# A change to a kernel

A Trainium2 kernel in Tile for eight cores. Each change is traced through the code before it is run; then its result is given, and at the end why.

## The inputs

From the reference program:

~~~python
D_MODEL = 1024
BATCH = 1
SEQ = 256
DEPTH = 2
N_META = 16
M_HEADS = 4
M_DQK = 128
M_DV = D_MODEL // M_HEADS
CHUNK = 64
PAD_FRONT = CHUNK - N_META
CONV_WIDTH = D_MODEL
CONV_K = 3
N_GROUPS = 4
EXP_PER_GROUP = 4
N_EXPERTS = N_GROUPS * EXP_PER_GROUP
TOP_K = 2
D_EXPERT = 256
EPS = 1e-6
F_BIAS = 3.0
QK_W = M_HEADS * M_DQK
V_W = M_HEADS * M_DV
IN_WIDTHS = (QK_W, QK_W, V_W, M_HEADS, M_HEADS, V_W, CONV_WIDTH, CONV_WIDTH, CONV_WIDTH, CONV_WIDTH)
IN_TOTAL = sum(IN_WIDTHS)
kernel_name = 'hybrid_mlstm_shortconv_hmoe'
_drawn_inputs = setup_float32
def setup_float32(seed: int = 0) -> dict:
    key = jax.random.key(0)
    ks = jax.random.split(key, 18)
    def nrm(k, shape, scale):
        return jax.random.normal(k, shape, jnp.float32) * scale
    b_if = jnp.concatenate([nrm(ks[4], (DEPTH, M_HEADS), 0.1),
                            F_BIAS + nrm(ks[5], (DEPTH, M_HEADS), 0.5)], axis=-1)
    return {
        'x': nrm(ks[0], (BATCH, SEQ, D_MODEL), 1.0),
        'meta_tokens': nrm(ks[1], (N_META, D_MODEL), 1.0),
        'norm_mix': 1.0 + nrm(ks[2], (DEPTH, D_MODEL), 0.05),
        'w_in': nrm(ks[3], (DEPTH, D_MODEL, IN_TOTAL), D_MODEL ** -0.5),
        'b_if': b_if,
        'conv_w': nrm(ks[6], (DEPTH, CONV_K, CONV_WIDTH), CONV_K ** -0.5),
        'mh_gain': 1.0 + nrm(ks[7], (DEPTH, V_W), 0.05),
        'w_out': nrm(ks[8], (DEPTH, D_MODEL, D_MODEL), D_MODEL ** -0.5),
        'norm_ffn': 1.0 + nrm(ks[9], (DEPTH, D_MODEL), 0.05),
        'w_group': nrm(ks[10], (DEPTH, D_MODEL, N_GROUPS), D_MODEL ** -0.5),
        'b_group': nrm(ks[11], (DEPTH, N_GROUPS), 0.01),
        'w_router': nrm(ks[12], (DEPTH, D_MODEL, N_EXPERTS), D_MODEL ** -0.5),
        'b_router': nrm(ks[13], (DEPTH, N_EXPERTS), 0.01),
        'w_gate': nrm(ks[14], (DEPTH, N_EXPERTS, D_MODEL, D_EXPERT), D_MODEL ** -0.5),
        'w_up': nrm(ks[15], (DEPTH, N_EXPERTS, D_MODEL, D_EXPERT), D_MODEL ** -0.5),
        'w_down': nrm(ks[16], (DEPTH, N_EXPERTS, D_EXPERT, D_MODEL), D_EXPERT ** -0.5),
        'norm_final': 1.0 + nrm(ks[17], (D_MODEL,), 0.05),
    }
def setup_float32(seed=0):
    import zlib
    import numpy as np
    out = dict(_drawn_inputs(seed))
    spreads = {}
    factors = {'b_router': 2.761}
    for name, (base, spread) in spreads.items():
        noise = np.random.default_rng([zlib.crc32(name.encode()), seed]).standard_normal(out[name].shape)
        drawn = base * np.exp(spread * noise) if base else spread * noise
        out[name] = jnp.asarray(drawn.astype(out[name].dtype))
    for name, factor in factors.items():
        out[name] = (out[name] * factor).astype(out[name].dtype)
    return out
def setup_inputs():
    return {k: jnp.asarray(v).astype(jnp.bfloat16) for k, v in setup_float32(0).items()}
~~~

## The kernel

This version passes the check below. Parts that the changes do not touch are left out, as marked.

~~~python
import math
from concourse import mybir
import concourse.bass as bass
F32 = mybir.dt.float32
BF = mybir.dt.bfloat16
ACT = mybir.ActivationFunctionType
ALU = mybir.AluOpType
ENG = mybir.EngineType
GROUPS = [list(range(8))]
MESH = ("core_a", "core_b", "hbm")
PAIRS = ("core_a", "core_b")
T = 272
TS = 34
KT = 8
EPS = 1e-6
STILE = [(0, 3), (3, 3), (6, 2)]
R = 3 * TS
NEG = 1.0e30
CAP = 16
# ... lines 20 to 22 left out
C_V, C_IF, C_K, C_Q = 0, 256, 258, 514
C_CX, C_CC, C_GM, C_GC, C_CB = 0, 258, 514, 770, 1026
W_COLS = 1282
# ... lines 26 to 33 left out
def flat(ap):
    return ap.rearrange("p a b -> p (a b)")
class Kern:
    def __init__(self, tc, ins, out, cpool, wpool, sb, ps):
        self.tc, self.nc, self.ins, self.out = tc, tc.nc, ins, out
        self.cpool, self.wpool, self.sb, self.ps = cpool, wpool, sb, ps
    def bank(self, name, dtype=F32):
        return self.ps.tile([128, 512 if dtype == F32 else 1024], dtype, name=name, tag="bank", bufs=8)
    def pair(self, name):
        return [self.bank(name) for _ in range(2)]
    def t(self, shape, name, dtype=F32, bufs=1, tag=None):
        return self.sb.tile(shape, dtype, name=name, tag=tag or name, bufs=bufs)
# ... lines 46 to 49 left out
    def constants(self):
        nc, c = self.nc, self.cpool
        self.ident_b = c.tile([128, 128], BF, name="ident_b")
        self.ones_b = c.tile([128, 128], BF, name="ones_b")
        self.ones_f = c.tile([128, T], F32, name="ones_f")
        self.triu = c.tile([128, T], F32, name="triu")
        self.ident_w = c.tile([128, T], F32, name="ident_w")
        self.cmask = c.tile([128, 128], F32, name="cmask")
        self.zero_f = c.tile([128, T], F32, name="zero_f")
        self.eps = c.tile([128, 3], F32, name="eps")
# ... lines 60 to 65 stand in the diff
        nc.vector.memset(self.eps[:, 1:2], math.log(256 * EPS))
# ... lines 67 to 83 stand in the diff
            self.nc.tensor.matmul(p[:], lhsT=self.ones_b[:], rhs=self.fill[:], start=True, stop=True)
    def load_x(self):
# ... lines 86 to 94 stand in the diff
        if W is None:
            W = dict(w=self.wpool.tile([128, KT, W_COLS], BF, name=f"win{l}", tag=f"win{l}"))
        w = W["w"]
        src = ins["w_in"][l].rearrange("(k p) c -> p k c", p=128)
# ... lines 99 to 107 left out
        for i in part:
            dst, off = offs[i]
            d = nc.sync.dma_start(out=w[:, :, dst:dst + 256], in_=src[:, :, bass.ds(off, 256)])
            if i == part[0] and after is not None:
                self.gate(d, after)
# ... lines 113 to 120 stand in the diff
        wif = W["wif"][:].rearrange("p k (a h) -> p k a h", a=2)
        nc.vector.tensor_copy(W["w"][:, :, C_IF:C_IF + 2].unsqueeze(3), wif[:, :, :, bass.ds(j, 1)])
        b = self.wpool.tile([128, 2], F32, name=f"bif{l}")
        bb = self.bif[:, l].rearrange("p (a h) -> p a h", a=2)
        nc.vector.tensor_copy(b[:].unsqueeze(2), bb[:, :, bass.ds(j, 1)])
        return b
# ... lines 127 to 143 stand in the diff
        return p[:, 0:n]
    def columns(self, rows, n, name):
        c = self.cpool.tile([128, n], F32, name=name)
        self.nc.vector.tensor_copy(c[:], self.turn_columns(rows, n))
        return c
    def load_wout(self, l, after=None):
# ... lines 150 to 156 left out
    def load_router(self, l, after=None):
        nc, ins = self.nc, self.ins
# ... lines 159 to 169 left out
        W["wr"] = self.wpool.tile([128, KT, 20], F32, name=f"wr{l}")
        nc.vector.tensor_copy(W["wr"][:], W["wr_b"][:])
# ... lines 172 to 174 left out
        wg = self.wpool.tile([128, 2, KT, 256], BF, name=f"wg{l}")
        wu = self.wpool.tile([128, 2, KT, 256], BF, name=f"wu{l}")
        wd = self.wpool.tile([128, 2, 2, 1024], BF, name=f"wd{l}")
        return dict(wg=wg, wu=wu, wd=wd)
    def load_expert(self, l, W, e, after=None):
        nc, ins = self.nc, self.ins
# ... lines 181 to 184 left out
    def load_down(self, l, W, after=None):
        nc, ins = self.nc, self.ins
        for e in range(2):
            d = nc.sync.dma_start(out=W["wd"][:, e], in_=ins["w_down"][l, e].rearrange("(f p) d -> p f d", p=128))
            if e == 0 and after is not None:
                self.gate(d, after)
# ... lines 191 to 240 stand in the diff
                for i in range(3):
# ... lines 242 to 283 stand in the diff
        nc.scalar.activation(e[:], e[:], ACT.Ln, bias=1.0)
# ... lines 285 to 299 stand in the diff
        nc.tensor.matmul(pb[0:R, 2:3], lhsT=self.ones_f[0:R, 0:R], rhs=nlf[0:R, 1:2], start=False, stop=True)
        acol, nbcol, scol = t([128, 3], "acol"), t([128, 3], "nbcol"), t([128, 3], "scol")
# ... lines 302 to 312 stand in the diff
            diag = ds[i][0:rows, s0:s0 + rows]
            nc.vector.tensor_tensor(diag, M[0:rows, s0:s0 + rows], self.cmask[0:rows, 0:rows], ALU.add)
# ... lines 315 to 332 stand in the diff
            pt = t([128, T], f"pt{i}", BF)
            nc.vector.tensor_tensor(pt[0:rows, s0:T], scs[i][0:rows, s0:T], ds[i][0:rows, s0:T], ALU.mult)
            pts.append(pt)
        acc = [self.bank("den"), self.bank("num"), self.bank("num")]
        den, num = acc[0], acc[1:]
        for i, (r0, n) in enumerate(STILE):
            s0, rows = r0 * TS, n * TS
            for j, p in enumerate(acc):
                lhs = vs[i][0:rows, (j - 1) * 128:j * 128] if j else self.ones_b[0:rows, :]
                nc.tensor.matmul(p[:, s0:T], lhsT=lhs, rhs=pts[i][0:rows, s0:T], start=(i == 0), stop=(i == 2))
        dsq = t([128, T], "dsq")
        sq = t([128, 3, T], "sq", BF)
# ... lines 345 to 354 left out
        nc.tensor.matmul(pss[:, 0:T], lhsT=self.ones_b[:], rhs=sq[:, 1, :], start=False, stop=True)
        rm = t([128, T], "rm")
        nc.scalar.activation(rm[:], pss[:, 0:T], ACT.Ln, scale=1.0 / 256, bias=self.eps[:, 2:3])
        nc.scalar.activation(rm[:], rm[:], ACT.Exp, scale=-0.5)
# ... lines 359 to 365 stand in the diff
        cx, cc = self.pair("cx"), self.pair("cc")
        for ks in (lo, hi):
# ... lines 368 to 421 stand in the diff
        with self.tc.collective(replica_groups=GROUPS, shared_outs=outs, sems=len(outs)) as cc:
            incs = [cc.remote_dma_broadcast_einops(o, i, remote_sem=s, **pattern)
                    for o, i, s in zip(outs, ins, cc.sems)]
            for o, s, inc in zip(outs, cc.sems, incs):
                cc.wait_inc(s, inc, acquire=[o])
    def out_proj(self, y, wo):
        nc = self.nc
        ya = self.t([128, 8, 4, TS], "y_all", BF)
        self.exchange([ya], [y], rearrange="R p S i t -> S p R i t")
# ... lines 431 to 436 left out
        ps = []
        for half in range(2):
            p = self.bank("po")
            for j in range(4):
                for c in range(8):
                    d = (4 * half + j) * 128
                    nc.tensor.matmul(p[:, j * TS:(j + 1) * TS], lhsT=wo[:, c, d:d + 128], rhs=ys[:, c // 2, c % 2, :],
# ... lines 444 to 520 stand in the diff
        nc, t = self.nc, self.t
        ngm = t([TS, 1], "ngm")
        nc.vector.tensor_scalar(ngm[:], gmax[:], -1.0, None, ALU.mult)
# ... lines 524 to 537 left out
        sel, den = t([TS, 16], "sel"), t([TS, 1], "rden")
# ... lines 539 to 544 left out
    def send(self, place, hn, rows=lambda: None):
        nc, t = self.nc, self.t
        P = t([TS, 4, CAP], "P", BF)
# ... lines 548 to 568 stand in the diff
        gv = gate[:].rearrange("t g (s e) -> t e g s", e=2)
        for e in range(2):
            self.nc.vector.tensor_tensor(G[:, e], both, gv[:, e].unsqueeze(3).to_broadcast([TS, 4, 2, CAP]), ALU.mult)
        return G
    def turn_slots(self, G, more=""):
# ... lines 574 to 578 left out
        nc.vector.tensor_copy(flat(GT[:]), p[:, 0:2 * TS])
        return GT
    def experts(self, xr, W, turn, zr):
        nc, t = self.nc, self.t
# ... lines 583 to 598 stand in the diff
            up(pu, W["wu"], e)
            nc.vector.tensor_tensor(flat(hid[e][:]), pu[:, 0:2 * N], flat(s[e][:]), ALU.mult)
        z = [t([128, 2, 512], f"z{e}", BF) for e in range(2)]
# ... lines 602 to 609 left out
        outs = [zr[e][:, half] for e in range(2) for half in range(2)]
        ins = [z[e][:, half] for e in range(2) for half in range(2)]
        self.exchange(outs, ins, rearrange="R (S c) d -> S (R c) d")
    def combine(self, zr, GT):
        nc = self.nc
        ps = []
        for half in range(2):
            p = self.bank("pz")
            for k in range(4):
                for e in range(2):
                    nc.tensor.matmul(p[:, k * TS:(k + 1) * TS], lhsT=zr[e][:, half, k * 128:(k + 1) * 128], rhs=GT[:, e],
# ... lines 621 to 629 stand in the diff
        gate = self.gate_weights(lg, gmax)
        nc.scalar.preload_act_table_set(SILU)
        G = self.weigh_slots(both, gate)
        full = t([1, 1], "full", mybir.dt.int32)
        box = {}
# ... lines 635 to 641 stand in the diff
        flag = nc.values_load(full[:], min_val=0, max_val=TS)
        with self.tc.If(flag > CAP):
            with self.tc.For_i(0, MORE, hint_engines=()):
                nc.vector.tensor_scalar(place[:], place[:], float(-CAP), None, ALU.add)
                both2, xr2 = self.send(place, hn)
                GT2 = self.turn_slots(self.weigh_slots(both2, gate), "x")
                nc.scalar.preload_act_table_set(SILU)
                zr2 = [t([128, 2, 512], f"zrx{e}", BF, tag=f"hn_all{e}") for e in range(2)]
                self.experts(xr2, W, lambda: None, zr2)
                ps = self.combine(zr2, GT2)
                for half in range(2):
# ... lines 653 to 670 stand in the diff
            incs = [cc.remote_dma_broadcast_einops(every[i], mine[i][:], remote_sem=cc.sems[i], repeat="R p d -> S p R d")
                    for i in range(2)]
            for i in range(2):
                cc.wait_inc(cc.sems[i], incs[i], acquire=[every[i]])
        for i in range(2):
            cols = slice(512 * i, 512 * i + 512)
            nc.sync.dma_start(out=self.out[0, 0:TS - 16, cols], in_=every[i][16:TS, 0, :])
# ... lines 678 to 701 stand in the diff
            mo[l].update(ro[l])
            ps = self.out_proj(y, wo[l])
            if l == 0:
                self.load_expert(0, mo[0], 1, after=self.last)
                self.load_down(0, mo[0])
# ... lines 707 to 726 stand in the diff
        tc.sbuf_pool(name="weights", bufs=1) as wpool,
        tc.sbuf_pool(name="work", bufs=1) as sb,
        tc.psum_pool(name="ps", bufs=8) as ps,
# ... lines 730 to 732 left out
~~~

## The check

Each version is built for the chip and then run in the instruction-level simulator with its race detector on. The run must end, and the outputs must be finite and agree with the reference within bounds. A version can fail by a data race, a semaphore race, a deadlock, NaN or inf, wrong values, a read of memory that it has not written, or a refusal by the build. The simulator fills memory that was never written with NaN and refuses most reads of bytes that still belong to an earlier tile. Tile gives a tile its slot at its first write; tiles of one tag take their slots in the order in which the code first writes them, while other ready work may be reordered; a deadlock over slots is found when the kernel is built.

## Change 1, to the kernel above

~~~diff
--- before.py
+++ after.py
@@ -60,6 +60,9 @@
         self.band = c.tile([128, 476], BF, name="band")
         self.fill = c.tile([128, 512], BF, name="fill")
         self.slot = c.tile([TS, 4, CAP], F32, name="slot")
+        nc.vector.memset(self.ones_b[:], 1.0)
+        nc.gpsimd.affine_select(out=self.ident_b[:], in_=self.ones_b[:], pattern=[[1, 128]],
+                                compare_op=ALU.is_equal, fill=0.0, base=0, channel_multiplier=-1)
         nc.vector.memset(self.fill[:], 1.0)
         nc.vector.memset(self.ones_f[:], 1.0)
         nc.vector.memset(self.eps[:, 0:1], EPS)
@@ -67,17 +70,15 @@
         nc.vector.memset(self.eps[:, 2:3], 1e-37)
         nc.gpsimd.affine_select(out=self.ident_w[:], in_=self.ones_f[:], pattern=[[1, T]],
                                 compare_op=ALU.is_equal, fill=0.0, base=0, channel_multiplier=-1)
-        nc.vector.memset(self.ones_b[:], 1.0)
         nc.vector.memset(self.zero_f[:], 0.0)
         self.ident_f = self.ident_w[:, 0:128]
-        nc.vector.tensor_copy(self.ident_b[:], self.ident_f)
         nc.gpsimd.affine_select(out=self.triu[:], in_=self.ones_f[:], pattern=[[1, T]],
                                 compare_op=ALU.is_ge, fill=0.0, base=0, channel_multiplier=-1)
+        nc.gpsimd.affine_select(out=self.band[:], in_=self.fill[:, 0:476], pattern=[[1, 476]],
+                                compare_op=ALU.is_equal, fill=0.0, base=-204, channel_multiplier=-1)
         nc.gpsimd.affine_select(out=self.cmask[:], in_=self.zero_f[:, 0:128], pattern=[[1, 128]],
                                 compare_op=ALU.is_ge, fill=NEG, base=0, channel_multiplier=-1)
         nc.gpsimd.iota(self.slot[:], pattern=[[0, 4], [1, CAP]], base=1, channel_multiplier=0, allow_small_or_imprecise_dtypes=True)
-        nc.gpsimd.affine_select(out=self.band[:], in_=self.fill[:, 0:476], pattern=[[1, 476]],
-                                compare_op=ALU.is_equal, fill=0.0, base=-204, channel_multiplier=-1)
     def warm(self, n):
         p = self.bank("spare")
         for _ in range(n):
@@ -86,9 +87,9 @@
         nc, x = self.nc, self.ins["x"]
         self.xt = self.wpool.tile([128, 3, 1024], BF, name="xt", tag="win1")
         nc.scalar.dma_start(out=self.xt[0:16, 0, :], in_=self.ins["meta_tokens"][:, :])
-        nc.scalar.dma_start(out=self.xt[16:R, 0, :], in_=x[0, 0:R - 16, :])
-        nc.scalar.dma_start(out=self.xt[0:R, 1, :], in_=x[0, R - 16:2 * R - 16, :])
-        nc.scalar.dma_start(out=self.xt[0:2 * TS, 2, :], in_=x[0, 2 * R - 16:256, :])
+        nc.sync.dma_start(out=self.xt[16:R, 0, :], in_=x[0, 0:R - 16, :])
+        nc.sync.dma_start(out=self.xt[0:R, 1, :], in_=x[0, R - 16:2 * R - 16, :])
+        nc.sync.dma_start(out=self.xt[0:2 * TS, 2, :], in_=x[0, 2 * R - 16:256, :])
     def load_mix(self, l, W=None, after=None):
         nc, ins, p = self.nc, self.ins, self.pid
         part = range(3) if W is None else range(3, 5)
@@ -113,8 +114,6 @@
             if i == 0:
                 W["wif"] = wif = self.wpool.tile([128, KT, 8], BF, name=f"wif{l}")
                 nc.sync.dma_start(out=wif[:], in_=src[:, :, 2048:2056])
-                if l == 0:
-                    self.load_rows1()
         return W
     def gate_columns(self, l, W):
         nc, j = self.nc, self.pid // 2
@@ -127,17 +126,18 @@
     def load_rows(self):
         nc, ins = self.nc, self.ins
         self.rows0 = self.cpool.tile([16, 128], BF, name="rows0")
-        nc.sync.dma_start(out=self.rows0[:], in_=ins["norm_mix"].rearrange("l (k p) -> (l k) p", p=128))
+        nc.scalar.dma_start(out=self.rows0[:], in_=ins["norm_mix"].rearrange("l (k p) -> (l k) p", p=128))
     def load_rows1(self):
         nc, ins = self.nc, self.ins
         self.rows1 = r = self.cpool.tile([40, 128], BF, name="rows1")
-        nc.sync.dma_start(out=r[0:16], in_=ins["norm_ffn"].rearrange("l (k p) -> (l k) p", p=128))
-        nc.sync.dma_start(out=r[16:24], in_=ins["norm_final"].rearrange("(k p) -> k p", p=128))
-        nc.sync.dma_start(out=r[24:28], in_=ins["mh_gain"].rearrange("l (i p) -> (l i) p", p=128))
-        nc.sync.dma_start(out=r[28:40], in_=ins["conv_w"].rearrange("l j (i p) -> (l j i) p", p=128))
+        nc.gpsimd.dma_start(out=r[0:16], in_=ins["norm_ffn"].rearrange("l (k p) -> (l k) p", p=128))
+        nc.gpsimd.dma_start(out=r[16:24], in_=ins["norm_final"].rearrange("(k p) -> k p", p=128))
+        nc.gpsimd.dma_start(out=r[24:28], in_=ins["mh_gain"].rearrange("l (i p) -> (l i) p", p=128))
+        nc.gpsimd.dma_start(out=r[28:40], in_=ins["conv_w"].rearrange("l j (i p) -> (l j i) p", p=128))
+    def load_bias(self):
+        nc, ins = self.nc, self.ins
         self.bif = self.cpool.tile([128, 2, 8], BF, name="bif")
-        for l in range(2):
-            nc.sync.dma_start(out=self.bif[:, l, :], in_=ins["b_if"][l:l + 1, :].partition_broadcast(128))
+        nc.gpsimd.dma_start(out=self.bif[:], in_=ins["b_if"][0:2, :].partition_broadcast(128))
     def turn_columns(self, rows, n):
         p = self.bank("pcol", BF)
         self.nc.tensor.transpose(p[:, 0:n], rows[:], self.ident_b[0:n, 0:n])
@@ -191,50 +191,26 @@
     def start(self, mix):
         nc = self.nc
         hn = self.t([128, KT, T], "hn_tok", BF)
-        eps = self.eps
         rows = [n * TS for _, n in STILE]
         x = [self.xt[0:rows[i], i, :] for i in range(3)]
-        ss = [self.t([128, 1], f"ssx{i}") for i in range(3)]
-        sq = [self.t([128, 1024], f"sqx{i}", BF, tag=f"recv{i}") for i in range(2)]
-        xn = [self.t([128, 1024], f"xn{i}", BF, tag=("part0", "part1", "hn_all0")[i]) for i in range(3)]
-        def rstd(i):
-            nc.scalar.activation(ss[i][0:rows[i]], ss[i][0:rows[i]], ACT.Ln, scale=1.0 / 1024, bias=eps[0:rows[i], 0:1])
-            nc.scalar.activation(ss[i][0:rows[i]], ss[i][0:rows[i]], ACT.Exp, scale=-0.5)
-        def scale(i):
-            nc.vector.tensor_scalar(xn[i][0:rows[i]], x[i], ss[i][0:rows[i]], None, ALU.mult)
-        def turn(i):
+        ss = self.t([128, 3], "ssx")
+        sq = self.t([128, 1024], "sqx", BF, tag="hn_all0")
+        sel = self.cpool.tile([128, 3, TS], BF, name="sel")
+        self.warm(3)
+        self.gmix = gcol = self.columns(self.rows0, 16, "gmix")
+        for i in range(3):
             n, s0 = rows[i], STILE[i][0] * TS
             p = self.bank("tp", BF)
             pv = p[:, 0:KT * n].rearrange("p (k t) -> p k t", t=n)
             for k in range(KT):
-                nc.tensor.transpose(pv[:, k, :], xn[i][0:n, k * 128:(k + 1) * 128], self.ident_b[0:n, 0:n])
-            def out():
-                nc.vector.tensor_tensor(hn[:, 0:6, s0:s0 + n], pv[:, 0:6, :],
-                                        gcol[:, 0:6].unsqueeze(2).to_broadcast([128, 6, n]), ALU.mult)
-                for k in range(6, KT):
-                    nc.scalar.mul(hn[:, k, s0:s0 + n], pv[:, k, :], gcol[:, k:k + 1])
-            return out
-        self.warm(4)
-        nc.scalar.activation(sq[0][0:rows[0]], x[0], ACT.Square, accum_out=ss[0][0:rows[0]])
-        rstd(0)
-        nc.vector.scalar_tensor_tensor(sq[1][0:rows[1]], x[1], 1.0, x[1], ALU.mult, ALU.mult, accum_out=ss[1][0:rows[1]])
-        scale(0)
-        rstd(1)
-        nc.scalar.activation(sq[0][0:rows[2]], x[2], ACT.Square, accum_out=ss[2][0:rows[2]])
-        rstd(2)
-        self.gmix = gcol = self.columns(self.rows0, 16, "gmix")
-        sel = self.cpool.tile([128, 3, TS], BF, name="sel")
+                nc.tensor.transpose(pv[:, k, :], self.xt[0:n, i, k * 128:(k + 1) * 128], self.ident_b[0:n, 0:n])
+            self.warm(1)
+            nc.scalar.activation(sq[0:n], x[i], ACT.Square, accum_out=ss[0:n, i:i + 1])
+            self.rstd(ss[0:n, i:i + 1], ss[0:n, i:i + 1])
+            nc.vector.tensor_tensor(hn[:, :, s0:s0 + n], pv, gcol[:, 0:KT].unsqueeze(2).to_broadcast([128, KT, n]), ALU.mult)
+        gates = self.gate_columns(0, mix)
         for i in range(3):
             nc.vector.tensor_copy(sel[:, i, :], self.band[:, bass.ds(self.pid * TS + (204 - R * i), TS)])
-        outs = [turn(0)]
-        scale(1)
-        outs.append(turn(1))
-        outs[0]()
-        scale(2)
-        outs[1]()
-        outs.append(turn(2))
-        gates = self.gate_columns(0, mix)
-        outs[2]()
         def rest():
             p = self.bank("tpo")
             for k in range(KT):
@@ -242,42 +218,62 @@
                     nc.tensor.matmul(p[:, k * TS:(k + 1) * TS], lhsT=self.xt[0:rows[i], i, k * 128:(k + 1) * 128],
                                      rhs=sel[0:rows[i], i, :], start=(i == 0), stop=(i == 2))
             pc = self.turn_columns(self.rows1, 40)
+            nc.vector.tensor_copy(self.cols[:], pc)
             nc.vector.tensor_copy(flat(h[:]), p[:, 0:T])
-            nc.vector.tensor_copy(self.cols[:], pc)
         h = self.t([128, KT, TS], "h_own", bufs=2)
         self.cols = self.cpool.tile([128, 40], F32, name="cols")
-        return hn, h, gates, rest
+        def row():
+            R_ = self.t([128, T], "Rrow")
+            nc.vector.tensor_copy(R_[:], self.spread(ss, "pR")[:, 0:T])
+            return R_[:]
+        return hn, h, gates, rest, row, lambda r: ss
     def proj(self, p, w, col, hm, ks):
         for k in ks:
             self.nc.tensor.matmul(p, lhsT=w[:, k, col:col + 128], rhs=hm(k), start=(k == 0), stop=(k == KT - 1))
     def neg_ln_sigmoid(self, out, x):
         self.nc.scalar.activation(out, x, ACT.Exp, scale=-1.0)
         self.nc.scalar.activation(out, out, ACT.Ln, bias=1.0)
-    def mlstm(self, l, hm, hs, W, b, y, rest):
+    def spread(self, col, name):
+        p = self.bank(name)
+        for i, (r0, n) in enumerate(STILE):
+            rows = n * TS
+            self.nc.tensor.matmul(p[:, r0 * TS:r0 * TS + rows], lhsT=col[0:rows, i:i + 1].to_broadcast([rows, 128]),
+                                  rhs=self.ident_f[0:rows, 0:rows], start=True, stop=True)
+        return p
+    def mlstm(self, l, hm, ht, W, b, y, rest, row, column):
         nc, t = self.nc, self.t
         w = W["w"]
         full, lo, hi = range(KT), range(4), range(4, KT)
         gif = t([128, 2, 3], "gif")
         nc.vector.memset(gif[:], 0.0)
-        vps = [self.bank("vps") for _ in STILE]
-        def vproj(i, ks):
-            r0, n = STILE[i]
-            rows = n * TS
-            for k in ks:
-                lhs = hs[:, k, r0 * TS:r0 * TS + rows]
-                nc.tensor.matmul(vps[i][0:rows, 0:258], lhsT=lhs, rhs=w[:, k, C_V:C_V + 258],
-                                 start=(k == 0), stop=(k == KT - 1))
-        for ks in (lo, hi) if l else (full,):
-            for i in range(3):
-                vproj(i, ks)
+        vs = [t([128, 256], f"v{i}", BF) for i in range(3)]
+        kT, qT = t([128, T], "kT", BF), t([128, T], "qT", BF)
+        def vproj(i):
+            rows = STILE[i][1] * TS
+            p = self.bank("vps")
+            for k in full:
+                nc.tensor.matmul(p[0:rows, 0:256], lhsT=ht(k, i), rhs=w[:, k, C_V:C_V + 256], start=(k == 0), stop=(k == KT - 1))
+            return p
+        def vcopy(i, p):
+            rows = STILE[i][1] * TS
+            nc.scalar.mul(vs[i][0:rows], p[0:rows, 0:256], rc[0:rows, i:i + 1])
+        pk = self.bank("kq")
+        if l:
+            self.proj(pk[:, 0:T], w, C_K, hm, lo)
+        else:
+            vp = [vproj(0), vproj(1)]
+        pg = self.bank("gates")
         for i, (r0, n) in enumerate(STILE):
-            nc.vector.tensor_copy(gif[0:n * TS, :, i], vps[i][0:n * TS, 256:258])
-        vs = [t([128, 256], f"v{i}", BF) for i in range(3)]
-        for i in range(2):
-            nc.scalar.copy(vs[i][0:R], vps[i][0:R, 0:256])
-        kq = self.pair("kq")
-        kT, qT = t([128, T], "kT", BF), t([128, T], "qT", BF)
-        self.proj(kq[0][:, 0:T], w, C_K, hm, full)
+            for k in full:
+                nc.tensor.matmul(pg[0:n * TS, 2 * i:2 * i + 2], lhsT=ht(k, i), rhs=w[:, k, C_IF:C_IF + 2], start=(k == 0), stop=(k == KT - 1))
+        if not l:
+            vp.append(vproj(2))
+        R_ = row()
+        rc = column(R_)
+        gv = pg[:, 0:6].rearrange("p (i a) -> p a i", a=2)
+        nc.vector.tensor_tensor(gif[0:R, :, 0:2], gv[0:R, :, 0:2], rc[0:R, 0:2].unsqueeze(1).to_broadcast([R, 2, 2]), ALU.mult)
+        nc.vector.tensor_scalar(gif[0:2 * TS, :, 2], gv[0:2 * TS, :, 2], rc[0:2 * TS, 2:3], None, ALU.mult)
+        self.proj(pk[:, 0:T], w, C_K, hm, hi if l else full)
         f, e, nlf, icol = t([128, 3], "f"), t([128, 3], "e"), t([128, 3], "nlf"), t([128, 3], "icol")
         nc.scalar.activation(e[:], gif[:, 1, :], ACT.Abs, bias=b[:, 1:2])
         nc.scalar.activation(e[:], e[:], ACT.Exp, scale=-1.0)
@@ -285,15 +281,12 @@
         nc.vector.tensor_scalar(icol[:], gif[:, 0, :], b[:, 0:1], None, ALU.add)
         nc.vector.tensor_scalar(f[:], gif[:, 1, :], b[:, 1:2], 0.0, ALU.add, ALU.min)
         nc.vector.tensor_tensor(nlf[:], e[:], f[:], ALU.subtract)
-        nc.scalar.copy(vs[2][0:2 * TS], vps[2][0:2 * TS, 0:256])
-        def spread(col, name):
-            p = self.bank(name)
-            for i, (r0, n) in enumerate(STILE):
-                rows = n * TS
-                nc.tensor.matmul(p[:, r0 * TS:r0 * TS + rows], lhsT=col[0:rows, i:i + 1].to_broadcast([rows, 128]),
-                                 rhs=self.ident_f[0:rows, 0:rows], start=True, stop=True)
-            return p
-        nc.vector.tensor_copy(kT[:], kq[0][:, 0:T])
+        if not l:
+            for i in range(3):
+                vcopy(i, vp[i])
+        pq = self.bank("kq")
+        self.proj(pq[:, 0:T], w, C_Q, hm, lo)
+        nc.vector.tensor_tensor(kT[:], pk[:, 0:T], R_, ALU.mult)
         pb = self.bank("pb")
         nc.tensor.matmul(pb[0:R, 0:3], lhsT=self.triu[0:R, 0:R], rhs=nlf[0:R, 0:3], start=True, stop=False)
         nc.tensor.matmul(pb[0:R, 1:3], lhsT=self.ones_f[0:R, 0:R], rhs=nlf[0:R, 0:1].to_broadcast([R, 2]), start=False, stop=False)
@@ -302,11 +295,22 @@
         nc.vector.tensor_tensor(acol[0:R], pb[0:R, 0:3], icol[0:R], ALU.add)
         nc.vector.scalar_tensor_tensor(scol[0:R], pb[0:R, 0:3], -0.5 * math.log(128.0), icol[0:R], ALU.add, ALU.add)
         nc.vector.tensor_copy(nbcol[0:R], pb[0:R, 0:3])
-        self.proj(kq[1][:, 0:T], w, C_Q, hm, lo)
-        pa = spread(acol, "pa")
+        self.proj(pq[:, 0:T], w, C_Q, hm, hi)
+        pa = self.spread(acol, "pa")
+        nc.vector.tensor_tensor(qT[:], pq[:, 0:T], R_, ALU.mult)
         M = t([128, T], "M")
         nc.vector.tensor_tensor_scan(M[:], pa[:, 0:T], self.zero_f[:], 0.0, ALU.max, ALU.add)
-        self.proj(kq[1][:, 0:T], w, C_Q, hm, hi)
+        if l:
+            vp = [vproj(0)]
+            vcopy(0, vp[0])
+        pnb = self.spread(nbcol, "pnb")
+        rest()
+        scs = []
+        for i, (r0, n) in enumerate(STILE):
+            s0, rows = r0 * TS, n * TS
+            p = self.bank("psc")
+            nc.tensor.matmul(p[0:rows, s0:T], lhsT=kT[:, s0:s0 + rows], rhs=qT[:, s0:T], start=True, stop=True)
+            scs.append(p)
         ds = [t([128, T], f"d{i}") for i in range(3)]
         for i, (r0, n) in enumerate(STILE):
             s0, rows = r0 * TS, n * TS
@@ -315,18 +319,13 @@
             nc.scalar.activation(diag, diag, ACT.Exp, scale=-1.0, bias=scol[0:rows, i:i + 1])
             if s0 + rows < T:
                 nc.scalar.activation(ds[i][0:rows, s0 + rows:T], M[0:rows, s0 + rows:T], ACT.Exp, scale=-1.0, bias=scol[0:rows, i:i + 1])
-        nc.vector.tensor_copy(qT[:], kq[1][:, 0:T])
-        pnb = spread(nbcol, "pnb")
-        rest()
+        if l:
+            for i in (1, 2):
+                vp.append(vproj(i))
+                vcopy(i, vp[i])
         floor = t([128, T], "floor")
         nc.vector.tensor_tensor(floor[:], M[:], pnb[:, 0:T], ALU.subtract)
         nc.scalar.activation(floor[:], floor[:], ACT.Exp, scale=-2.0, bias=self.eps[:, 1:2])
-        scs = []
-        for i, (r0, n) in enumerate(STILE):
-            s0, rows = r0 * TS, n * TS
-            p = self.bank("psc")
-            nc.tensor.matmul(p[0:rows, s0:T], lhsT=kT[:, s0:s0 + rows], rhs=qT[:, s0:T], start=True, stop=True)
-            scs.append(p)
         pts = []
         for i, (r0, n) in enumerate(STILE):
             s0, rows = r0 * TS, n * TS
@@ -359,7 +358,7 @@
         nc.vector.tensor_tensor(y[:, :, 0:2, :].rearrange("p r h t -> p h r t"), nums[:].rearrange("p h (r t) -> p h r t", t=TS),
                                 rm[:].rearrange("p (r t) -> p r t", t=TS).unsqueeze(1).to_broadcast([128, 2, 8, TS]), ALU.mult)
         self.warm(3)
-    def shortconv(self, l, hm, W, y, rest):
+    def shortconv(self, l, hm, W, y, rest, row):
         nc, t = self.nc, self.t
         w = W["w"]
         full, lo, hi = range(KT), range(4), range(4, KT)
@@ -368,54 +367,58 @@
             self.proj(cx[0][:, 0:T], w, C_CX, hm, ks)
             self.proj(cx[1][:, 0:T], w, C_CX + 128, hm, ks)
             self.proj(cc[0][:, 0:T], w, C_CC, hm, ks)
+        R_ = row()
         self.proj(cc[1][:, 0:T], w, C_CC + 128, hm, full)
         rest()
+        r2 = t([128, T], "r2", tag="floor")
+        nc.vector.tensor_tensor(r2[:], R_, R_, ALU.mult)
         u, cxs, cv = t([128, 2, T + 2], "u"), t([128, 2, T], "cxs", tag="lg"), t([128, 2, T], "cv", tag="nums")
         nc.vector.memset(u[:, :, 0:2], 0.0)
-        for h in range(2):
-            nc.scalar.copy(cxs[:, h, :], cx[h][:, 0:T])
-            nc.vector.tensor_tensor(u[:, h, 2:T + 2], cc[h][:, 0:T], cxs[:, h, :], ALU.mult)
-            g = lambda j: self.cols[:, 28 + 6 * l + 2 * j + h:29 + 6 * l + 2 * j + h]
-            nc.vector.tensor_scalar(cv[:, h, :], u[:, h, 2:T + 2], g(2), None, ALU.mult)
-            nc.vector.scalar_tensor_tensor(cv[:, h, :], u[:, h, 1:T + 1], g(1), cv[:, h, :], ALU.mult, ALU.add)
-            nc.vector.scalar_tensor_tensor(cv[:, h, :], u[:, h, 0:T], g(0), cv[:, h, :], ALU.mult, ALU.add)
+        g = lambda j, h: self.cols[:, 28 + 6 * l + 2 * j + h:29 + 6 * l + 2 * j + h]
         gm, gc, cb = self.pair("gm"), self.pair("gc"), self.pair("cb")
         sm, sg = t([128, 2, T], "sgm"), t([128, 2, T], "sgc", tag="sg")
+        def sigmoid(s, h, p, col):
+            self.proj(p[h][:, 0:T], w, col + 128 * h, hm, full)
+            nc.vector.tensor_tensor(s[:, h, :], p[h][:, 0:T], R_, ALU.mult)
+            self.neg_ln_sigmoid(s[:, h, :], s[:, h, :])
+            nc.scalar.activation(s[:, h, :], s[:, h, :], ACT.Exp, scale=-1.0)
+        for h in range(2):
+            nc.vector.tensor_tensor(cxs[:, h, :], cx[h][:, 0:T], r2[:], ALU.mult)
+            nc.vector.tensor_tensor(u[:, h, 2:T + 2], cc[h][:, 0:T], cxs[:, h, :], ALU.mult)
+            nc.scalar.mul(cv[:, h, :], u[:, h, 2:T + 2], g(2, h))
+        for h in range(2):
+            sigmoid(sm, h, gm, C_GM)
+            nc.vector.scalar_tensor_tensor(cv[:, h, :], u[:, h, 1:T + 1], g(1, h), cv[:, h, :], ALU.mult, ALU.add)
+            nc.vector.scalar_tensor_tensor(cv[:, h, :], u[:, h, 0:T], g(0, h), cv[:, h, :], ALU.mult, ALU.add)
+            nc.vector.tensor_tensor(cv[:, h, :], cv[:, h, :], R_, ALU.mult)
         for h in range(2):
             c = 24 + 2 * l + h
-            self.proj(gm[h][:, 0:T], w, C_GM + 128 * h, hm, full)
-            self.neg_ln_sigmoid(sm[:, h, :], gm[h][:, 0:T])
-            nc.scalar.activation(sm[:, h, :], sm[:, h, :], ACT.Exp, scale=-1.0)
+            sigmoid(sg, h, gc, C_GC)
             nc.vector.tensor_scalar(y[:, :, h, :], sm[:, h, :].rearrange("p (r t) -> p r t", t=TS), self.cols[:, c:c + 1], None, ALU.mult)
-        for h in range(2):
-            self.proj(gc[h][:, 0:T], w, C_GC + 128 * h, hm, full)
-            self.neg_ln_sigmoid(sg[:, h, :], gc[h][:, 0:T])
-            nc.scalar.activation(sg[:, h, :], sg[:, h, :], ACT.Exp, scale=-1.0)
             nc.vector.tensor_tensor(cv[:, h, :], cv[:, h, :], sg[:, h, :], ALU.mult)
         for h in range(2):
             self.proj(cb[h][:, 0:T], w, C_CB + 128 * h, hm, full)
             nc.vector.tensor_tensor(y[:, :, 2 + h, :], cb[h][:, 0:T].rearrange("p (r t) -> p r t", t=TS),
                                     cv[:, h, :].rearrange("p (r t) -> p r t", t=TS), ALU.mult)
         self.warm(3)
-    def mixer(self, l, hn, W, b, hook):
+    def mixer(self, l, hn, W, b, hook, row, column):
         nc = self.nc
         if l:
-            hs = self.t([128, KT, T], "hn_tok", BF)
-            for k in range(KT):
-                self.copied = nc.vector.tensor_copy(hs[:, k, :].rearrange("p (r t) -> p r t", t=TS), hn[k // 4][:, :, k % 4, :])
             hm = lambda k: hn[k // 4][:, :, k % 4, :]
-            hook(self.copied)
+            ht = lambda k, i: hn[k // 4][:, STILE[i][0]:STILE[i][0] + STILE[i][1], k % 4, :]
+            came = self.t([1, 2], "came", BF)
+            hook(nc.vector.tensor_copy(came[:], hn[1][0:1, 0, 0, 0:2]))
             rest = lambda: None
         else:
-            hs = hn
             hm = lambda k: hn[:, k, :]
+            ht = lambda k, i: hn[:, k, STILE[i][0] * TS:(STILE[i][0] + STILE[i][1]) * TS]
             rest = hook
         y = self.t([128, 8, 4, TS], f"y{l}", BF)
         nc.gpsimd.memset(y[:, :, 2:4, :], 0.0)
         with self.tc.If(self.pid % 2 == 0) as cmp:
-            self.mlstm(l, hm, hs, W, b, y, rest)
+            self.mlstm(l, hm, ht, W, b, y, rest, row, column)
         with cmp.Else():
-            self.shortconv(l, hm, W, y, rest)
+            self.shortconv(l, hm, W, y, rest, row)
         return y
     def exchange(self, outs, ins, **pattern):
         outs, ins = [o[:] for o in outs], [i[:] for i in ins]
@@ -444,77 +447,91 @@
                                      start=(c == 0), stop=(c == 7))
             ps.append(p)
         return ps
-    def residual(self, ps, h):
+    def residual(self, ps, h, gcol, dt=BF):
         nc, t = self.nc, self.t
         hnew = t([128, KT, TS], "h_own", bufs=2)
         sq = t([128, KT, TS], "nsq", BF, bufs=2)
+        hg = [t([128, 4, TS], ("hg" if dt == F32 else "hb") + str(half), dt, bufs=2) for half in range(2)]
         for half in range(2):
             ks = slice(4 * half, 4 * half + 4)
             nc.vector.tensor_tensor(flat(hnew[:, ks]), ps[half][:, 0:4 * TS], flat(h[:, ks]), ALU.add)
+            nc.vector.tensor_tensor(hg[half][:], hnew[:, ks], gcol[:, ks].unsqueeze(2).to_broadcast([128, 4, TS]), ALU.mult)
             nc.scalar.activation(sq[:, ks], hnew[:, ks], ACT.Square)
-        return hnew, sq
-    def scaled(self, h, gcol):
-        hg = self.t([128, KT, TS], "hg", bufs=2)
-        for half in range(2):
-            ks = slice(4 * half, 4 * half + 4)
-            self.nc.vector.tensor_tensor(hg[:, ks], h[:, ks], gcol[:, ks].unsqueeze(2).to_broadcast([128, 4, TS]), ALU.mult)
-        return hg
+        return hnew, sq, hg
     def rstd(self, out, ssum):
         n = out.shape[0]
         self.nc.scalar.activation(out, ssum, ACT.Ln, scale=1.0 / 1024, bias=self.eps[0:n, 0:1])
         self.nc.scalar.activation(out, out, ACT.Exp, scale=-0.5)
-    def norm(self, h, sq, gcol):
+    def gather(self, hb, sq):
         nc, t = self.nc, self.t
         p = self.bank("pn")
         for k in range(KT):
             nc.tensor.matmul(p[:, 0:TS], lhsT=self.ones_b[:], rhs=sq[:, k, :], start=(k == 0), stop=(k == KT - 1))
-        hg = self.scaled(h, gcol)
-        r = t([128, TS], "rstd", bufs=2)
+        r = t([128, TS], "rstd")
         self.rstd(r[:], p[:, 0:TS])
-        hns = []
-        for half in range(2):
-            hn = t([128, 4, TS], f"hn_own{half}", BF, bufs=2)
-            nc.vector.tensor_tensor(hn[:], hg[:, 4 * half:4 * half + 4], r[:].unsqueeze(1).to_broadcast([128, 4, TS]), ALU.mult)
-            hns.append(hn)
-        return hns
-    def gather(self, hns):
-        outs = [self.t([128, 8, 4, TS], f"hn_all{i}", BF) for i in range(2)]
-        self.exchange(outs, hns, repeat="R p k t -> S p R k t")
-        return outs
-    def route(self, h, sq, gcol, W):
-        nc, t = self.nc, self.t
-        hg = self.scaled(h, gcol)
-        hb = t([128, KT, TS], "hgb", BF)
-        for half in range(2):
-            nc.scalar.copy(hb[:, 4 * half:4 * half + 4], hg[:, 4 * half:4 * half + 4])
+        outs = [t([128, 8, 4, TS], f"hn_all{i}", BF) for i in range(2)]
+        every = t([128, 8, TS], "Rrow")
+        with self.tc.collective(replica_groups=GROUPS, shared_outs=[o[:] for o in outs] + [every[:]], sems=3) as cc:
+            incs = [cc.remote_dma_broadcast_einops(outs[i][:], hb[i][:], remote_sem=cc.sems[i], repeat="R p k t -> S p R k t")
+                    for i in range(2)]
+            incs.append(cc.remote_dma_broadcast_einops(every[:], r[:], remote_sem=cc.sems[2], repeat="R p t -> S p R t"))
+            for o, sem, inc in zip(outs + [every], cc.sems, incs):
+                cc.wait_inc(sem, inc, acquire=[o[:]])
+        def column(row):
+            pr, rc = self.bank("pr"), t([128, 3], "rcolumns")
+            for i, (r0, n) in enumerate(STILE):
+                nc.tensor.matmul(pr[0:n * TS, i:i + 1], lhsT=row[0:1, r0 * TS:(r0 + n) * TS], rhs=self.ones_f[0:1, 0:1], start=True, stop=True)
+            nc.vector.tensor_copy(rc[0:R, 0:2], pr[0:R, 0:2])
+            nc.vector.tensor_copy(rc[0:2 * TS, 2:3], pr[0:2 * TS, 2:3])
+            return rc
+        return outs, lambda: flat(every[:]), column
+    def column_rstd(self, sq):
         pc = self.bank("pc")
-        for k in range(KT):
-            nc.tensor.matmul(pc[0:TS, 0:1], lhsT=sq[:, k, :], rhs=self.ones_b[:, 0:1], start=(k == 0), stop=(k == KT - 1))
-        rc = t([TS, 1], "rcol", bufs=2)
-        self.rstd(rc[:], pc[0:TS, 0:1])
+        def half(i):
+            for k in range(4 * i, 4 * i + 4):
+                self.nc.tensor.matmul(pc[0:TS, 0:1], lhsT=sq[:, k, :], rhs=self.ones_b[:, 0:1], start=(k == 0), stop=(k == KT - 1))
+            if i:
+                rc = self.t([TS, 1], "rcol", bufs=2)
+                self.rstd(rc[:], pc[0:TS, 0:1])
+                return rc
+        return half
+    def route(self, hg, sq, W):
+        nc, t = self.nc, self.t
+        hb = [t([128, 4, TS], f"hb{half}", BF, bufs=2) for half in range(2)]
+        norm = self.column_rstd(sq)
         p = self.bank("plog")
-        for k in range(KT):
-            nc.tensor.matmul(p[0:TS, 0:20], lhsT=hg[:, k, :], rhs=W["wr"][:, k, :], start=(k == 0), stop=(k == KT - 1))
-        pt = self.bank("pt", BF)
-        for k in range(KT):
-            nc.tensor.transpose(pt[0:TS, k * 128:(k + 1) * 128], hb[:, k, :], self.ident_b[:])
+        pt = [self.bank("pt", BF) for _ in range(2)]
+        def logits(i):
+            for k in range(4):
+                nc.tensor.matmul(p[0:TS, 0:20], lhsT=hg[i][:, k, :], rhs=W["wr"][:, 4 * i + k, :],
+                                 start=(i == 0 and k == 0), stop=(i == 1 and k == 3))
+        def turn(i):
+            for k in range(4):
+                nc.tensor.transpose(pt[i][0:TS, k * 128:(k + 1) * 128], hb[i][:, k, :], self.ident_b[:])
+        nc.scalar.copy(hb[0][:], hg[0][:])
+        logits(0)
+        norm(0)
+        turn(0)
+        nc.scalar.copy(hb[1][:], hg[1][:])
+        logits(1)
+        rc = norm(1)
+        turn(1)
         lg = t([TS, 20], "logits")
         nc.vector.scalar_tensor_tensor(lg[:], p[0:TS, 0:20], rc[:], W["br"][:], ALU.mult, ALU.add)
         gmax = t([TS, 1], "gmax")
         nc.vector.tensor_reduce(gmax[:], lg[:, 0:4], mybir.AxisListType.X, ALU.max)
         one = t([TS, 4], "one")
         nc.vector.tensor_scalar(one[:], lg[:, 0:4], gmax[:], None, ALU.is_ge)
-        hn = t([TS, 1024], "hn_rows", BF)
-        nc.scalar.mul(hn[:, 0:512], pt[0:TS, 0:512], rc[:])
-        pp = self.bank("place")
+        hn = [t([TS, 512], f"hn_rows{i}", BF) for i in range(2)]
+        nc.scalar.mul(hn[0][:], pt[0][0:TS, 0:512], rc[:])
+        pp, pm = self.bank("place"), self.bank("counts")
         nc.tensor.matmul(pp[0:TS, 0:4], lhsT=self.triu[0:TS, 0:TS], rhs=one[:], start=True, stop=True)
+        nc.tensor.matmul(pm[:, 0:4], lhsT=self.ones_f[0:TS, 0:128], rhs=one[:], start=True, stop=True)
+        nc.vector.tensor_scalar(hn[1][:], pt[1][0:TS, 0:512], rc[:], None, ALU.mult)
         place = t([TS, 4], "place")
-        pm = self.bank("counts")
-        nc.tensor.matmul(pm[:, 0:4], lhsT=self.ones_f[0:TS, 0:128], rhs=one[:], start=True, stop=True)
         nc.vector.tensor_tensor(place[:], pp[0:TS, 0:4], one[:], ALU.mult)
         self.most = t([128, 1], "most")
         def rows():
-            nc.vector.tensor_scalar(hn[:, 512:1024], pt[0:TS, 512:1024], rc[:], None, ALU.mult)
             nc.vector.tensor_reduce(self.most[:], pm[:, 0:4], mybir.AxisListType.X, ALU.max)
         return hn, place, lg, gmax, rows
     def gate_weights(self, lg, gmax):
@@ -548,21 +565,20 @@
         nc.vector.tensor_tensor(P[:], place[:].unsqueeze(2).to_broadcast([TS, 4, CAP]), self.slot[:], ALU.is_equal)
         rows()
         both = P[:].unsqueeze(2).to_broadcast([TS, 4, 2, CAP])
-        xs = t([128, 8, KT * CAP + 2], "xs", BF)
-        nc.vector.tensor_copy(xs[:, :, KT * CAP:], self.most[:].unsqueeze(2).to_broadcast([128, 8, 2]))
+        xs = [t([128, 8, 4 * CAP + 2 * half], f"xs{half}", BF) for half in range(2)]
+        nc.vector.tensor_copy(xs[1][:, :, 4 * CAP:], self.most[:].unsqueeze(2).to_broadcast([128, 8, 2]))
         for half in range(2):
             p = self.bank("pgat")
             for k in range(4):
-                d = (4 * half + k) * 128
-                nc.tensor.matmul(p[:, k * 128:(k + 1) * 128], lhsT=hn[:, d:d + 128], rhs=both, start=True, stop=True)
-            dst = xs[:, :, 4 * half * CAP:4 * (half + 1) * CAP].rearrange("p s (k c) -> p k s c", c=CAP)
+                nc.tensor.matmul(p[:, k * 128:(k + 1) * 128], lhsT=hn[half][:, k * 128:(k + 1) * 128], rhs=both, start=True, stop=True)
+            dst = xs[half][:, :, 0:4 * CAP].rearrange("p s (k c) -> p k s c", c=CAP)
             src = p[:].rearrange("p (k s c) -> p k s c", k=4, s=8)
             if half:
                 self.sent = nc.scalar.copy(dst, src)
             else:
                 nc.vector.tensor_copy(dst, src)
-        xr = t([128, 8, KT * CAP + 2], "xr", BF)
-        self.exchange([xr], [xs], rearrange="R p S c -> S p R c")
+        xr = [t([128, 8, 4 * CAP + 2 * half], f"xr{half}", BF) for half in range(2)]
+        self.exchange(xr, xs, rearrange="R p S c -> S p R c")
         return both, xr
     def weigh_slots(self, both, gate):
         G = self.t([TS, 2, 4, 2, CAP], "G", BF)
@@ -583,16 +599,25 @@
         N = 8 * CAP
         def up(p, w, e):
             for f in range(2):
-                for k in range(KT):
-                    nc.tensor.matmul(p[:, f * N:(f + 1) * N], lhsT=w[:, e, k, f * 128:(f + 1) * 128],
-                                     rhs=xr[:, :, k * CAP:(k + 1) * CAP], start=(k == 0), stop=(k == KT - 1))
+                mm(p[:, f * N:(f + 1) * N], w, e, f, range(KT))
+        def mm(p, w, e, f, ks):
+            for k in ks:
+                nc.tensor.matmul(p, lhsT=w[:, e, k, f * 128:(f + 1) * 128],
+                                 rhs=xr[k // 4][:, :, (k % 4) * CAP:(k % 4 + 1) * CAP], start=(k == 0), stop=(k == KT - 1))
         hid = [t([128, 2, N], f"hid{e}", BF) for e in range(2)]
         s = [t([128, 2, N], f"silu{e}") for e in range(2)]
         for e in range(2):
-            pg = self.bank("pg")
-            up(pg, W["wg"], e)
-            nc.scalar.activation(flat(s[e][:]), pg[:, 0:2 * N], ACT.Silu)
-            if e:
+            if e == 0:
+                pf = self.pair("pg")
+                for ks in (range(4), range(4, KT)):
+                    for f in range(2):
+                        mm(pf[f][:, 0:N], W["wg"], e, f, ks)
+                for f in range(2):
+                    nc.scalar.activation(s[e][:, f], pf[f][:, 0:N], ACT.Silu)
+            else:
+                pg = self.bank("pg")
+                up(pg, W["wg"], e)
+                nc.scalar.activation(flat(s[e][:]), pg[:, 0:2 * N], ACT.Silu)
                 nc.scalar.preload_act_table_set(LNEXP)
                 turn()
             pu = self.bank("pu")
@@ -621,9 +646,9 @@
                                      start=(e == 0), stop=(e == 1))
             ps.append(p)
         return ps
-    def moe(self, l, h, sq, gcol, W, prefetch):
-        nc, t = self.nc, self.t
-        hn, place, lg, gmax, rows = self.route(h, sq, gcol, W)
+    def moe(self, l, h, sq, hg, W, prefetch):
+        nc, t = self.nc, self.t
+        hn, place, lg, gmax, rows = self.route(hg, sq, W)
         both, xr = self.send(place, hn, rows)
         prefetch(self.sent)
         self.warm(4)
@@ -635,7 +660,7 @@
         def turn():
             box["GT"] = self.turn_slots(G)
             most = t([1, 1], "most1")
-            nc.vector.tensor_reduce(most[:], xr[0:1, :, KT * CAP:KT * CAP + 1].rearrange("p s c -> p (s c)"), mybir.AxisListType.X, ALU.max)
+            nc.vector.tensor_reduce(most[:], xr[1][0:1, :, 4 * CAP:4 * CAP + 1].rearrange("p s c -> p (s c)"), mybir.AxisListType.X, ALU.max)
             nc.vector.tensor_copy(full[:], most[:])
         zr = [t([128, 2, 512], f"zr{e}", BF) for e in range(2)]
         self.experts(xr, W, turn, zr)
@@ -653,18 +678,17 @@
                     ks = slice(4 * half, 4 * half + 4)
                     nc.vector.tensor_tensor(flat(h[:, ks]), ps[half][:, 0:4 * TS], flat(h[:, ks]), ALU.add)
         return self.combine(zr, box["GT"])
-    def finish(self, hns):
+    def finish(self, hb, sq):
         nc = self.nc
-        self.warm(1)
+        norm = self.column_rstd(sq)
         mine = [self.t([TS, 512], f"mine{i}", BF) for i in range(2)]
+        pf = [self.bank("pf", BF) for _ in range(2)]
         for half in range(2):
-            p = self.bank("pf", BF)
             for k in range(4):
-                nc.tensor.transpose(p[0:TS, k * 128:(k + 1) * 128], hns[half][:, k, :], self.ident_b[:])
-            if half:
-                nc.vector.tensor_copy(mine[half][:], p[0:TS, 0:512])
-            else:
-                nc.scalar.copy(mine[half][:], p[0:TS, 0:512])
+                nc.tensor.transpose(pf[half][0:TS, k * 128:(k + 1) * 128], hb[half][:, k, :], self.ident_b[:])
+            rc = norm(half)
+        nc.scalar.mul(mine[0][:], pf[0][0:TS, 0:512], rc[:])
+        nc.vector.tensor_scalar(mine[1][:], pf[1][0:TS, 0:512], rc[:], None, ALU.mult)
         ev = self.wpool.tile([TS, 2, 8, 512], BF, name="every", tag="win0")
         every = [ev[:, i] for i in range(2)]
         with self.tc.collective(replica_groups=GROUPS, shared_outs=every, sems=2) as cc:
@@ -678,24 +702,26 @@
             nc.scalar.dma_start(out=self.out[0, TS - 16:256, cols].rearrange("(r t) d -> t r d", t=TS), in_=every[i][:, 1:8, :])
     def run(self):
         nc = self.nc
+        self.load_rows()
         self.load_x()
         nc.scalar.preload_act_table_set(LNEXP)
         self.pid = nc.partition_id()
-        self.load_rows()
         self.constants()
+        self.load_bias()
+        self.load_rows1()
         mix = [self.load_mix(0), None]
         self.load_mix(0, mix[0])
         wo = [self.load_wout(0), None]
         ro = [self.load_router(0), None]
         mo = [self.alloc_moe(0), self.alloc_moe(1)]
         self.load_expert(0, mo[0], 0)
-        hn, h, gates, rest = self.start(mix[0])
+        hn, h, gates, rest, row, column = self.start(mix[0])
         def second(inst):
             self.load_mix(1, mix[1], after=inst)
             wo[1] = self.load_wout(1)
             ro[1] = self.load_router(1)
         for l in range(2):
-            y = self.mixer(l, hn, mix[l], gates, second if l else rest)
+            y = self.mixer(l, hn, mix[l], gates, second if l else rest, row, column)
             for k in ("wr", "br"):
                 if k not in ro[l]:
                     self.router_f32(l, ro[l])
@@ -707,20 +733,19 @@
             else:
                 self.load_expert(1, mo[1], 0, after=self.last)
                 self.load_expert(1, mo[1], 1)
-            h, sq = self.residual(ps, h)
+            h, sq, hg = self.residual(ps, h, self.cols[:, 8 * l:8 * l + 8], F32)
             def prefetch(inst):
                 if l == 0:
                     mix[1] = self.load_mix(1, after=inst)
                 else:
                     self.load_down(1, mo[1], after=inst)
-            ps = self.moe(l, h, sq, self.cols[:, 8 * l:8 * l + 8], mo[l], prefetch)
-            h, sq = self.residual(ps, h)
+            ps = self.moe(l, h, sq, hg, mo[l], prefetch)
+            h, sq, hb = self.residual(ps, h, self.cols[:, 16:24] if l else self.gmix[:, 8:16])
             if l == 0:
-                hn = self.gather(self.norm(h, sq, self.gmix[:, 8:16]))
-                self.warm(6)
+                hn, row, column = self.gather(hb, sq)
+                self.warm(5)
                 gates = self.gate_columns(1, mix[1])
-        hno = self.norm(h, sq, self.cols[:, 16:24])
-        self.finish(hno)
+        self.finish(hb, sq)
 def kernel(tc, ins, outs):
     with (
         tc.sbuf_pool(name="const", bufs=1) as cpool,
~~~

### Trace

1. Inventory, in diff order.
- constants: `ident_b` now comes from an affine_select over `ones_b`; `band` moves up.
- load_x, load_rows, load_rows1, load_bias: DMAs change queues; `bif` becomes one DMA.
- start: transposes raw `xt`; `ss` is [128,3]; `sqx` takes tag `hn_all0`; it also returns `row` and `column`.
- mlstm and shortconv: the token scale moves to after the projections (`R_`, `rc`, `r2`); banks are reordered.
- mixer: the `hs` copy goes; `ht` and `came` are new.
- residual: also returns `hg`/`hb`. gather: sends unnormalised `hb` plus `r` into `every` (tag `Rrow`) with three semaphores.
- route, send, experts, moe, finish: `hn_rows`, `xs`, `xr` split in halves; `column_rstd` accumulates in two calls.

2. Constants. `ones_b` is memset before `ident_b` selects from it. `fill` and `zero_f` are memset before `band` and `cmask`. `ident_w` still reads `ones_f` after its memset. All selects read and write SBUF, which GpSimd may touch. Nothing is read early.

3. Loads. `xt[0:16,0]` is on ACT and the other three on SP, all disjoint; the transposes read `xt[0:n,i]` with n = 102, 102, 68, exactly the rows written. `rows0` is loaded before `columns(self.rows0, 16, ...)`. `rows1` gets 16+8+4+12 = 40 rows, and `turn_columns(self.rows1, 40)` reads 40. Does `bif` keep its layout? `b_if[0:2,:]` broadcast over 128 should give [128,2,8], matching `self.bif[:]`, and `gate_columns` reads `self.bif[:, l]`. That requires `partition_broadcast` to prepend the dimension; the former [1,8] operand does not settle that. A small uncertainty stays.

4. start, trip i=0: n=102, and pv uses 8·102 = 816 of 1024 bf16. Block k starts at byte 204k, a multiple of 4, with even runs, so each transposed element lands at its own address by the PSUM rule in the Trainium skill. Trip 2: n=68, 544 columns. `accum_out=ss[0:n, i:i+1]` is then passed to `rstd`, whose eps slice has n rows. Are `ss[68:128,2]` or `ss[102:128]` read? `spread` uses `col[0:rows, i:i+1]`, vcopy uses `rc[0:rows, i:i+1]`, and gif uses `rc[0:R, 0:2]` and `rc[0:2 * TS, 2:3]`. No unwritten row is touched.

5. mlstm gates. `pg` has three groups in columns 0:2, 2:4, 4:6, each finished over all eight k before the next start. A start clears bits of the bank, not data, so completed sums stay. `gv` turns (i a) to [p,a,i]; rows 68 to 101 of i=2 are not read. `gif` was memset to zero, so the remaining rows are zero when Abs reads 128 partitions. For l=0 `vp` is filled by vproj(0), (1), (2) before vcopy; for l=1 vproj(0) precedes vcopy(0), then 1 and 2. All of `vs` is written before the numerator loop.

6. Open accumulations: `pk` at l=1 is lo, then gates and `pr`, then hi; `pq` is lo, `pb`, hi, `pa`. Each lives in its own bank, so no start clears another's bits.

7. Do eight banks suffice? For l=0 first writes run vps0, vps1, gates, vps2, pR, kq, pq, pb, pa, pnb, tpo, pcol, psc×3. Through pb that is eight. For pa, gates has been released by gif, pR by the `Rrow` copy, the vps by vcopy, and pk by kT, all earlier in code. At the score matmuls the live ones are pnb, psc×3 and perhaps tpo and pcol, six. At l=1 vps1 and vps2 join pnb and psc×3, again six. den and num follow the pts reads that free psc. No cycle forms.

8. Algebra of mlstm: hn is g·x without r. k and q take `R_` along the token axis; v, i and f take `rc` per source token. The floor uses M and pnb only, both from scaled gates. The -0.5·ln 128 term is still in scol. Values agree with the old form.

9. shortconv: `r2` = R², cxs = cx·r2, u = cc·cxs, so each token carries its own r² before the convolution mixes tokens. Afterwards cv is multiplied by `R_` for cb. The gates use p·R_ and sigmoid through three in-place ACT steps. u columns 0:2 are memset before `u[:, h, 0:T]` is read. `cols` is written by rest() before `g(2, h)`. Banks: cx0, cx1, cc0, pR, cc1, tpo, pcol are seven, and gm0 the eighth; gm1 can take pR, already released. `r2` shares `floor` at the same size. The DVE products each have at most one PSUM input.

10. mixer at l=1: removing `hs` leaves ht as `hn[k//4][:, r0:r0+n, k%4, :]`, [128,3,34] or [128,2,34], as stationary operand, 102 or 68 columns. Is that legal? Dim 0 still steps partitions, and the SBUF page gives an operand several element step/count pairs. Moving operands already have this form. `came` reads `hn[1]` and gates the prefetch, after gather's acquire. The removed copies guarded nothing else visible.

11. gather: outs and `every` with three semaphores, one per stream; each wait uses its own sem and inc and acquires its own tile. r is [128,34] and every [128,8,34], matching "R p t -> S p R t". Every one of r's 128 partitions is written, since lhsT is `ones_b`. Does `Rrow` collide with l=0's R_? It has one slot, and the new tile must wait for the old one's release; the collective's shared outputs follow the same path as `hn_all0`, which `sqx` also used. `column` builds rc from row 0 with K=1 matmuls and copies exactly the rows written.

12. residual and route: `hb` tags have two slots and first writes run route, residual, route, residual; each earlier reader (transposes, gather) precedes the reuse. `hg0`/`hg1` have two slots as well. logits(0), logits(1) form one group in plog; norm(0), norm(1) one group in pc, start at k=0 and stop at 7. `pt[i]` has its own bank. `hn[0]` and `hn[1]` are both written before send's matmuls.

13. send: halves are 64 and 66 wide; the count goes to `xs[1][:, :, 64:66]`, and moe reads `xr[1][0:1, :, 64:65]`. Expert k=0 reads xr[0] 0:16, k=4 xr[1] 0:16, k=7 xr[1] 48:64. Two outs get two semaphores from `len(outs)`. In the overflow loop `xr0` and `xr1` are reused after the expert matmuls, and for `xr1` also most1, have read them, and `self.most` persists.

14. experts e=0: `pf[0]` and `pf[1]` interleave in separate banks, then two Silu halves fill s[0]. For e=1, preload and turn() stay in the else. finish: `rc` is None after half 0 and the tile after half 1, before both uses. `mine` is written fully.

15. Space: `Rrow` adds 1088 bytes and `hb` 1088; the old `hn_own` (1088), `hgb` (544), a second `rstd` and the tags `recv0`, `recv1`, `part0` and `part1` of the old start (2048 each) go. The work pool shrinks.

16. Weighing: no race, stale read or slot cycle appears. The riskiest new access is `every` arriving remotely in `Rrow`; `cc.wait_inc(sem, inc, acquire=[o[:]])` closes it. Remaining doubt lies with the builder's view of the `b_if` broadcast and the strided stationary operand. The forecast is a pass.

Verdict before the run: it passes the check (chance of passing: 82 in 100).

### Result

The version was refused by the build.

~~~text
AssertionError: matmul: the stationary operand (lhsT) lowers to [[1088, 128], [136, 3], [1, 34]], which must be a [K, M] pattern with exactly one free dimension (got 3 dims including the partition dim); slice or rearrange lhsT so its free dims merge (the compiler back end: "RHS AP can only have one free dimension")
~~~

## Trying a fix

The message refuses an `lhsT` of `[[1088, 128], [136, 3], [1, 34]]`. A gathered `hn[k // 4]` is [128, 8, 4, 34], so a partition row has 8·4·34 = 1088 elements and consecutive ranks lie 4·34 = 136 apart. The new l=1 line `ht = lambda k, i: hn[k // 4][:, STILE[i][0]:STILE[i][0] + STILE[i][1], k % 4, :]` takes three ranks of one k. Since 136 is not 34, the two free dims cannot merge, and the `gates` and `vproj` matmuls both pass it as the stationary operand. `hm` is only a moving operand and may stay. A repair can supply contiguous token columns per k. Copying into `hn_tok` does so without altering the layout that the gather delivers; `y`, `row` and `column` need nothing. The other printed stationary slices have one free dim.

~~~diff
--- before.py
+++ after.py
@@ -406,5 +406,8 @@
         if l:
             hm = lambda k: hn[k // 4][:, :, k % 4, :]
-            ht = lambda k, i: hn[k // 4][:, STILE[i][0]:STILE[i][0] + STILE[i][1], k % 4, :]
+            hs = self.t([128, KT, T], "hn_tok", BF)
+            for k in range(KT):
+                nc.vector.tensor_copy(hs[:, k, :].rearrange("p (r t) -> p r t", t=TS), hn[k // 4][:, :, k % 4, :])
+            ht = lambda k, i: hs[:, k, STILE[i][0] * TS:(STILE[i][0] + STILE[i][1]) * TS]
             came = self.t([1, 2], "came", BF)
             hook(nc.vector.tensor_copy(came[:], hn[1][0:1, 0, 0, 0:2]))
~~~

Each `ht` slice becomes 102 or 68 consecutive columns, one free dim, for `gates` and `vproj` alike. `hn_tok` already has a 4352-byte slot from l=0, whose readers end before the second layer, so neither space nor a slot cycle is added; all 272 columns of every k are written. What remains is a fault that the refusal hid, such as the three-stream gather into `Rrow` or the reordered banks, since no simulation has run yet. A pass is likely. Chance of passing: 82 in 100.

The patched version passed the check.

The pass confirms that a flat copy satisfies the builder and that the check finds no second fault in the patched version; it was not run on a chip. The patch cures the fault for the check. It gives up part of the change: the eight layer-1 copies into `hn_tok` return. They stand before `tc.If`, so the cores that take the `shortconv` arm make them too, though only `mlstm` reads `hs`; moving them into the `mlstm` arm is an option.

## Why change 1 failed

The deciding rule comes from the message: a stationary operand is a [K, M] pattern with exactly one free dimension. Before the change the layer-1 `hs` copy met it: `vproj` took its `lhsT` from contiguous columns of `hs`, values and gate columns in one matmul, while the strided view reached TensorE only as `rhs`, through `hm` in `proj`.

On a chip. The build refuses this version, so no program exists and nothing reaches a chip.

The trace in hindsight. Step 10 went wrong: "Dim 0 still steps partitions, and the SBUF page gives an operand several element step/count pairs. Moving operands already have this form." It carried a general operand layout, and the moving operand's freedom, over to `lhsT`. The removed lines gave the warning: the passing mixer copied `hn` into a flat `hs`, and its `vproj` took `lhs = hs[:, k, r0 * TS:r0 * TS + rows]`. Of the removed copies, step 10 asked only what they guarded, not why they produced a flat layout.

Step 16 named the strided stationary operand as a doubt but ranked it below the arrival of `every`. The `b_if` broadcast that step 3 left open stands unchanged in the patched version, which passed.

To carry over. When a change gives a plain matmul (no `perf_mode`) a new lhsT slice, for instance by removing a copy that flattened a tile, work out its strides: the builder accepts such a stationary operand only if its free dimensions merge into one, though a moving operand may keep several.
